# A change to a kernel

A Trainium2 kernel in Tile. Each change is traced through the code before it is run; then its result is given, and at the end why.

## The inputs

From the reference program:

~~~python
D_MODEL = 1024
BATCH = 1
SEQ = 1024
DEPTH = 1
DEC_BATCH = 1
DEC_SEQ = 512
PAST_LEN = 128
D_RNN = D_MODEL
RG_BLOCKS = 16
RG_BW = D_RNN // RG_BLOCKS
RG_C = 8.0
CONV_W = 4
CONV_LEFT = 2
HEAD_DIM = 64
HEADS_PER_GROUP = 8
ATT_GROUPS = ((128, 1), (512, 4), (2048, 16))
N_GROUPS = len(ATT_GROUPS)
ATT_W = N_GROUPS * HEADS_PER_GROUP * HEAD_DIM
ATT_OUT = HEADS_PER_GROUP * HEAD_DIM
ATT_BLOCK = 64
ROT_DIM = HEAD_DIM // 4
ROPE_THETA = 500000.0
D_FF = ((-(-8 * D_MODEL // 3) + 255) // 256) * 256
N_MOD = 6
EPS = 1e-6
NEG_INF = -1e30
IN_SPLITS = (D_RNN, 2 * D_RNN, 2 * D_RNN + ATT_W, 2 * D_RNN + 2 * ATT_W, 2 * D_RNN + 3 * ATT_W)
IN_COLS = 2 * D_RNN + 3 * ATT_W + 2 * D_MODEL
kernel_name = 'griffin_dilated_window_adaln_encoder'
_drawn_inputs = setup_inputs
def setup_inputs(seed: int = 0) -> dict:
    key = jax.random.key(seed)
    ks = jax.random.split(key, 24)
    def nrm(k, shape, s):
        return jax.random.normal(k, shape, jnp.float32) * s
    a0 = jax.random.uniform(ks[15], (DEPTH, 2, D_RNN), jnp.float32, minval=0.9, maxval=0.999)
    return {
        'x_prompt': nrm(ks[0], (BATCH, SEQ, D_MODEL), 1.0),
        'x_sample': nrm(ks[1], (DEC_BATCH, DEC_SEQ, D_MODEL), 1.0),
        'c_prompt': nrm(ks[2], (BATCH, D_MODEL), 1.0),
        'c_sample': nrm(ks[3], (DEC_BATCH, D_MODEL), 1.0),
        'w_ada': nrm(ks[4], (DEPTH, D_MODEL, N_MOD * D_MODEL), 0.5 * D_MODEL ** -0.5),
        'b_ada': nrm(ks[5], (DEPTH, N_MOD * D_MODEL), 0.01),
        'norm1_g': 1.0 + nrm(ks[6], (DEPTH, D_MODEL), 0.02),
        'w_in': nrm(ks[7], (DEPTH, D_MODEL, IN_COLS), D_MODEL ** -0.5),
        'conv_w': nrm(ks[8], (DEPTH, CONV_W, D_RNN), CONV_W ** -0.5),
        'conv_b': nrm(ks[9], (DEPTH, D_RNN), 0.01),
        'rg_wa': nrm(ks[10], (DEPTH, 2, RG_BLOCKS, RG_BW, RG_BW), RG_BW ** -0.5),
        'rg_ba': nrm(ks[11], (DEPTH, 2, RG_BLOCKS, RG_BW), 0.01),
        'rg_wx': nrm(ks[12], (DEPTH, 2, RG_BLOCKS, RG_BW, RG_BW), RG_BW ** -0.5),
        'rg_bx': nrm(ks[13], (DEPTH, 2, RG_BLOCKS, RG_BW), 0.01),
        'rg_lambda': jnp.log(a0) - jnp.log1p(-a0),
        'w_br_rnn': nrm(ks[16], (DEPTH, D_RNN, D_MODEL), D_RNN ** -0.5),
        'w_br_attn': nrm(ks[17], (DEPTH, ATT_OUT, D_MODEL), ATT_OUT ** -0.5),
        'w_out': nrm(ks[18], (DEPTH, D_MODEL, D_MODEL), D_MODEL ** -0.5),
        'norm2_g': 1.0 + nrm(ks[19], (DEPTH, D_MODEL), 0.02),
        'w_ffn_in': nrm(ks[20], (DEPTH, D_MODEL, 2 * D_FF), D_MODEL ** -0.5),
        'w_ffn_out': nrm(ks[21], (DEPTH, D_FF, D_MODEL), D_FF ** -0.5),
        'final_g': 1.0 + nrm(ks[22], (D_MODEL,), 0.02),
    }
def setup_inputs(seed=0):
    import zlib
    import numpy as np
    out = dict(_drawn_inputs(seed))
    spreads = {}
    factors = {'b_ada': 4.696,
     'norm1_g': 8.0,
     'conv_b': 8.0,
     'rg_ba': 41.61,
     'rg_bx': 37.085,
     'norm2_g': 8.0,
     'final_g': 8.057}
    for name, (base, spread) in spreads.items():
        noise = np.random.default_rng([zlib.crc32(name.encode()), seed]).standard_normal(out[name].shape)
        drawn = base * np.exp(spread * noise) if base else spread * noise
        out[name] = __import__('jax').numpy.asarray(drawn.astype(out[name].dtype))
    for name, factor in factors.items():
        out[name] = (out[name] * factor).astype(out[name].dtype)
    return out
~~~

## The kernel

This version passes the check below. Parts that the changes do not touch are left out, as marked.

~~~python
from collections import deque
from contextlib import ExitStack
import numpy as np
import concourse.bass as bass
import concourse.tile as tile
from concourse import mybir
# ... lines 7 to 12 stand in the diff
P = 128
D = 1024
KD = 8
SEQS = ((0, 1024), (1024, 512))
T = 1536
NCH = 3
CH = 512
NT = 12
NFF = 22
# ... lines 22 to 28 stand in the diff
    d = DILS[g]
    blocks, tiles = [], []
    if g == 2:
        for i in range(NT):
            blocks.append((P * i, P))
            tiles.append((P * i, P, 256 if i < 8 else 384, [(i, 0, P)]))
        return blocks, tiles
    for base, n in SEQS:
        L = n // d
        for r in range(d):
# ... lines 39 to 44 left out
            first = len(blocks)
# ... lines 46 to 60 left out
):
    nc = tc.nc
    v, s, g_, pe, sp = nc.vector, nc.scalar, nc.gpsimd, nc.tensor, nc.sync
    def dram(name, shape):
        if dbg is not None and name in dbg:
            return dbg[name]
        return tc.dram_tile(shape, F32, name=name)
# ... lines 68 to 70 left out
    mergd = dram("mergd", [KD, P, T])
    x1d = dram("x1d", [T, D])
    ffd = dram("ffd", [NFF, P, T])
    gtd = dram("gtd", [2, 2, D])
    if manual:
        ctx.enter_context(tc.manual_schedule())
    const = ctx.enter_context(tc.tile_pool(name="const", bufs=1))
    act1 = ctx.enter_context(tc.tile_pool(name="act1", bufs=6))
    wts = ctx.enter_context(tc.tile_pool(name="wts", bufs=2))
    tmp = ctx.enter_context(tc.tile_pool(name="tmp", bufs=2))
    psm = ctx.enter_context(tc.tile_pool(name="psm", bufs=4, space=PSUM))
    pss = ctx.enter_context(tc.tile_pool(name="pss", bufs=4, space=PSUM))
    def mmb():
        return psm.tile([P, CH], F32, tag="mm", name="mm")
# ... lines 85 to 91 stand in the diff
    side = deque()
    debt = [0.0]
    def drive(gen, rate=1.0):
        for _ in gen:
            debt[0] += rate
            while debt[0] >= 1.0:
                debt[0] -= 1.0
                if side:
                    side.popleft()()
# ... lines 101 to 109 left out
        def load(self, n):
            while self.nl < min(n, len(self.srcs)):
                t = self.pool.tile(self.shape, F32, tag=self.tags[0], bufs=self.rb, name="wraw")
                sp.dma_start(out=t, in_=self.srcs[self.nl])
                self.raws[self.nl] = t
                self.nl += 1
        def split(self, n):
            while self.ns < min(n, len(self.srcs)):
                t = self.raws.pop(self.ns)
                hi = self.pool.tile(self.shape, F32R, tag=self.tags[1], name="whi")
                lo = self.pool.tile(self.shape, F32R, tag=self.tags[2], name="wlo")
                split(t, hi, lo)
                self.parts[self.ns] = (hi, lo)
                self.ns += 1
        def get(self, i):
            self.load(i + 1)
            self.split(i + 1)
            return self.parts.pop(i)
        def ahead(self, i):
            self.load(i + 2)
            self.split(i + 2)
            self.load(i + 3)
    def split(t, hi, lo):
        s.copy(out=hi, in_=t)
        v.tensor_tensor(out=lo, in0=t, in1=hi.bitcast(F32), op=ALU.subtract)
    def mm3(ps, w, xs, nk, k0=0, first=True, last=True):
        hi, lo = w
# ... lines 137 to 143 left out
    def rstd(dst, ss, n):
# ... lines 145 to 147 left out
        s.sqrt(out=b, in_=a)
        v.reciprocal(out=dst, in_=b)
        v.tensor_tensor(out=b, in0=dst, in1=dst, op=ALU.mult)
        v.tensor_tensor(out=b, in0=b, in1=a, op=ALU.mult)
        v.tensor_scalar(out=b, in0=b, scalar1=-0.5, scalar2=1.5, op0=ALU.mult, op1=ALU.add)
        v.tensor_tensor(out=dst, in0=dst, in1=b, op=ALU.mult)
# ... lines 154 to 162 stand in the diff
            zorder.append(mgs.pop(0))
    zorder += mgs[:NR]
    for g in range(3):
        for j in range(4):
# ... lines 167 to 233 stand in the diff
        ps = mmb()
        W = (lambda k: hi[:, k], lambda k: lo[:, k])
        X = (lambda k: hh[:, k], lambda k: hl[:, k])
        half = nk // 2
        mm3(ps, W, X, half, last=False)
        yield None
        mm3(ps, W, X, nk, k0=half, first=False)
        yield ps
    zi = [0]
    def ztile(evac):
# ... lines 244 to 246 left out
        for cc in range(NCH):
            for ps in zgroup(w, cc):
                if ps is not None:
                    evac(ps, cc)
                if cc == 0 and ps is None:
                    zs.ahead(i)
                yield
    def zpair(*evacs):
# ... lines 255 to 261 stand in the diff
                        evacs[e](ps, cc)
                        if cc == 2 and e == 0:
                            zs.ahead(i)
                    yield
        zs.ahead(i + 1)
    mgi = [0]
    def mg_evac(i):
        def f(ps, cc):
            t = tmp.tile([P, CH], F32, tag="t2", name="gs")
            s.activation(out=t, in_=ps, func=AF.Sigmoid)
            g_.dma_start(out=gated[i, :, cc * CH:(cc + 1) * CH], in_=t)
        return f
    def mg_tile():
# ... lines 275 to 280 stand in the diff
        ta = pr.tile([P, 16], F32, name="ta")
        tb = pr.tile([P, 16], F32, name="tb")
        tu = pr.tile([P, 16], F32, name="tu")
        lam = vec[:, 88:104]
        v.tensor_scalar(out=ta, in0=lam, scalar1=-1.0, scalar2=None, op0=ALU.mult)
        v.tensor_tensor(out=tu, in0=ta, in1=lam, op=ALU.min)
# ... lines 287 to 301 left out
        def big(nm, dt=F32):
            return pr.tile([P, T], dt, tag="r", bufs=11, name=nm)
        def xr_evac(xp):
            def f(ps, cc):
                o = 2 + cc * CH if cc < 2 else 1028
                s.copy(out=xp[:, o:o + CH], in_=ps)
            return f
        def gr_evac(gg):
            def f(ps, cc):
                s.copy(out=gg[:, cc * CH:(cc + 1) * CH], in_=ps)
            return f
# ... lines 313 to 326 stand in the diff
            return hi, lo
        def rnn_side(j, xp, gwp):
            R = {}
            def conv():
                xc = R["xc"] = big("xc")
                cw = [vec[:, 16 + 4 * j + n:17 + 4 * j + n] for n in range(4)]
# ... lines 333 to 338 left out
            def csplit():
# ... lines 340 to 343 left out
            def gate(cc, dd):
# ... lines 345 to 356 left out
            def decay(dd):
                def f():
                    r, i = R[f"r{dd}"], R[f"i{dd}"]
                    a0 = R[f"a{dd}"] = big("a0")
                    s.activation(out=a0, in_=r, func=AF.Exp, scale=kk[:, 1, dd, j:j + 1])
                    s.activation(out=r, in_=r, func=AF.Tanh, scale=kk[:, 2, dd, j:j + 1])
                    g_.tensor_tensor(out=i, in0=i, in1=R["xc"], op=ALU.mult)
                    v.scalar_tensor_tensor(out=r, in0=a0, scalar=1.0, in1=r, op0=ALU.add, op1=ALU.mult)
                    v.tensor_scalar(out=a0, in0=r, scalar1=-1.0, scalar2=1.0, op0=ALU.mult, op1=ALU.add)
                    v.scalar_tensor_tensor(out=r, in0=a0, scalar=1.0, in1=r, op0=ALU.add, op1=ALU.mult)
                return f
            def roots():
                for dd in range(2):
                    s.sqrt(out=R[f"r{dd}"], in_=R[f"r{dd}"])
            def scan(dd):
                def f():
                    r, i, a0 = R[f"r{dd}"], R[f"i{dd}"], R[f"a{dd}"]
                    v.tensor_tensor(out=i, in0=i, in1=r, op=ALU.mult)
                    for b0, n in SEQS:
                        a_, u_, o_ = a0[:, b0:b0 + n], i[:, b0:b0 + n], r[:, b0:b0 + n]
                        if dd:
                            a_, u_, o_ = a_[:, ::-1], u_[:, ::-1], o_[:, ::-1]
                        v.tensor_tensor_scan(out=o_, data0=a_, data1=u_, initial=0.0, op0=ALU.mult, op1=ALU.add)
                return f
            def gelu():
                gg = R["gg"]
                s.activation(out=gg, in_=gg, func=AF.Gelu_apprx_tanh)
            def fin():
                e0 = R["r0"]
# ... lines 386 to 418 stand in the diff
    with ExitStack() as sc:
        pa = sc.enter_context(tc.tile_pool(name="pa", bufs=2))
        rp = pa.tile([P, 2, T], F32, name="rp", bufs=1)
        mk = pa.tile([P, 512], F32, name="mk", bufs=1)
        sp.dma_start(out=rp, in_=rope)
        sp.dma_start(out=mk, in_=mask)
# ... lines 425 to 431 left out
        def rope_evac(dst, d, scale):
            def f(ps, cc):
                t1 = pa.tile([P, CH], F32, tag="t1", name="t1")
                sh = pa.tile([P, CH], F32, tag="sh", name="sh")
                cols = slice(cc * CH, (cc + 1) * CH)
                v.scalar_tensor_tensor(out=t1, in0=ps, scalar=scale, in1=rp[:, 0, cols], op0=ALU.mult, op1=ALU.mult)
                v.stream_shuffle(sh, ps, SHUF)
                v.scalar_tensor_tensor(out=sh, in0=sh, scalar=scale, in1=rp[:, 1, cols], op0=ALU.mult, op1=ALU.mult)
                v.tensor_tensor(out=fold(dst, cc, d), in0=unf(t1, d), in1=unf(sh, d), op=ALU.add)
            return f
        def v_evac(dst, d):
            def f(ps, cc):
                s.copy(out=fold(dst, cc, d), in_=unf(ps, d))
            return f
        def att_side(g, j, qf, kf, vf):
# ... lines 447 to 453 left out
                def f():
                    ps = sdb()
                    n0 = order[lo]
                    w = blocks[n0][1]
                    for n in range(lo, hi):
                        o, w = blocks[order[n]]
                        pe.transpose(ps[:w, (n - lo) * P:(n - lo + 1) * P], vf[:, o:o + w], idt)
                    s.copy(out=vt[:w, lo:hi, :], in_=ps[:w, :(hi - lo) * P].rearrange("p (n m) -> p n m", m=P))
# ... lines 462 to 466 left out
            S = {}
# ... lines 468 to 544 left out
        for _ in range(NA):
            drive(mg_tile())
        drain()
    a2 = ctx.enter_context(ExitStack())
    act2 = a2.enter_context(tc.tile_pool(name="act2", bufs=4))
    def big2(nm, shape, dt=F32R):
# ... lines 551 to 589 stand in the diff
        def comb():
            S = {}
            def load(t):
                o3 = pc.tile([P, 3, 4, OW], F32, tag="o3", bufs=2, name="o3")
                for g in range(3):
                    d = DILS[g]
                    if t < 8:
                        src, tt = od[g][0:1024], t
                    else:
                        src, tt = od[g][1024:T], t - 8
# ... lines 600 to 603 left out
            def work(t):
                o3 = S[t]
# ... lines 606 to 620 left out
                v.reciprocal(out=w(11), in_=w(10))
                for g in range(3):
                    v.tensor_tensor(out=w(7 + g), in0=w(4 + g), in1=w(11), op=ALU.mult)
                full = [P, 4, 2, 64]
                for g in range(3):
# ... lines 626 to 633 stand in the diff
                cc = t // 4
                if t % 4 == 0:
                    att.append(big2("att", [P, 2, 4, CH]))
                ps = sdb()
                for j in range(4):
                    pe.transpose(ps[:, j * P:(j + 1) * P], a[:, j, :], idt)
                cols = slice((t % 4) * P, (t % 4 + 1) * P)
                ps3 = ps.rearrange("p (j m) -> p j m", j=4)
                hi = att[cc][:, 0, :, cols]
# ... lines 643 to 646 left out
            for i in range(NT + 2):
                def f(i=i):
                    if i >= 2:
                        tr(i - 2)
                    if i < NT:
                        work(i)
                        if i + 2 < NT:
                            load(i + 2)
# ... lines 655 to 661 stand in the diff
            rnn.append((rh, rl))
            def f(k):
                a = wts.tile([P, 2, CH], F32, tag="raw", name="rraw")
                sp.dma_start(out=a, in_=rnnd[k:k + 2, :, cc * CH:(cc + 1) * CH].rearrange("k p n -> p k n"))
                split(a, rh[:, k:k + 2], rl[:, k:k + 2])
# ... lines 667 to 677 left out
                rnn_load(cc)
        drive(last2(), 1.0)
    wo = []
    was = Stream([w_bra[j].rearrange("p (k m) -> p k m", k=KD) for j in range(KD)])
    with ExitStack() as sc:
# ... lines 683 to 690 stand in the diff
                r = []
                for e in range(2):
                    t = pb.tile([P, CH], F32, tag=f"g{e}", bufs=2, name="gt")
                    sp.dma_start(out=t, in_=gated[8 * e + j, :, cc * CH:(cc + 1) * CH])
                    r.append(t)
                gq.append(r)
        gload(0)
        gload(1)
        def mgroup(wa, wb, j, cc):
            gr, ga = gq.popleft()
            for ps in zgroup(wa, cc, rnn[cc]):
                if ps is not None:
                    v.tensor_tensor(out=gr, in0=ps, in1=gr, op=ALU.mult)
                yield
# ... lines 705 to 741 stand in the diff
        ms = Stream([mergd[:, :, t * P:(t + 1) * P].rearrange("k p n -> p k n") for t in range(NT)])
        def h2tiles(cc):
            pool, tag = (act1, "a") if cc == 0 else (act2, "b")
            h2.append(tuple(pool.tile([P, KD, CH], F32R, tag=tag, name=nm) for nm in ("h2h", "h2l")))
        gt1 = {}
        def wo_tile(t):
            q = 0 if t < 8 else 1
            if q not in gt1:
                gt1[q] = pw.tile([P, D], F32, tag="gt", name="gt1")
                sp.dma_start(out=gt1[q], in_=gtd[0, q:q + 1, :].partition_broadcast(P).rearrange("p a d -> p (a d)"))
            xin = pw.tile([P, D], F32, tag="xin", bufs=2, name="xin")
            sp.dma_start(out=xin, in_=x[t * P:(t + 1) * P, :])
            mh, ml = ms.get(t)
            pp = [mmb(), mmb()]
            for k in range(KD):
                wh, wl_ = wo[k // 4]
                kk_ = k % 4
                for (lt, w) in ((mh, wh), (mh, wl_), (ml, wh)):
                    for e in range(2):
                        pe.matmul(pp[e], lhsT=lt[:, k], rhs=w[:, kk_, e * CH:(e + 1) * CH],
# ... lines 762 to 768 stand in the diff
                v.tensor_tensor(out=pp[e], in0=pp[e], in1=gt1[q][:, cols], op=ALU.mult)
                v.tensor_tensor(out=xin[:, cols], in0=pp[e], in1=xin[:, cols], op=ALU.add)
                s.activation(out=pp[e], in_=xin[:, cols], func=AF.Square, accum_out=st[:, 2 * t + e:2 * t + e + 1])
            g_.dma_start(out=x1d[t * P:(t + 1) * P, :], in_=xin)
            v.tensor_tensor(out=st[:, 2 * t:2 * t + 1], in0=st[:, 2 * t:2 * t + 1], in1=st[:, 2 * t + 1:2 * t + 2],
                            op=ALU.add)
            xs = pw.tile([P, D], F32, tag="xs", name="xs")
            rstd(st[:, 48:49], st[:, 2 * t:2 * t + 1], 1)
            v.tensor_scalar(out=xs, in0=xin, scalar1=st[:, 48:49], scalar2=None, op0=ALU.mult)
            def f():
# ... lines 779 to 781 left out
                cols = slice((t % 4) * P, (t % 4 + 1) * P)
                for b in range(2):
                    ps = sdb()
                    tt = tmp.tile([P, 4, P], F32, tag="t2", name="tt")
# ... lines 786 to 788 left out
                    for n in range(4):
                        k = 4 * b + n
                        s.activation(out=tt[:, n], in_=ps[:, n * P:(n + 1) * P], func=AF.Identity,
                                     scale=AB[:, 2, q, k:k + 1], bias=AB[:, 3, q, k:k + 1])
                    hi = h2[cc][0][:, 4 * b:4 * b + 4, cols]
                    v.tensor_copy(out=hi, in_=tt)
                    v.tensor_tensor(out=h2[cc][1][:, 4 * b:4 * b + 4, cols], in0=tt, in1=hi.bitcast(F32),
# ... lines 796 to 803 stand in the diff
        sg = {}
        def fg_evac(ps, cc):
            sg[cc] = pf.tile([P, CH], F32, tag="sg", bufs=4, name="sg")
            s.activation(out=sg[cc], in_=ps, func=AF.Silu)
        def fu_evac(i, ps, cc):
# ... lines 809 to 816 left out
        def ffn_in():
            w2 = [fis.get(0), fis.get(1)]
            for cc in range(NCH):
                for e in range(2):
                    yield from grp(w2[e], cc, e, 0)
            for i in range(2, 2 * NFF):
                w = fis.get(i)
                for cc in range(NCH):
# ... lines 825 to 841 stand in the diff
            if q not in gt2:
# ... lines 843 to 881 stand in the diff
def cols(a):
    return np.ascontiguousarray(a.reshape(-1, KD, P).transpose(2, 0, 1)).reshape(P, -1)
def layouts(i):
    i = {k: np.asarray(a) for k, a in i.items()}
    w_ada, b_ada = i["w_ada"][0], i["b_ada"][0]
    o = {}
# ... lines 888 to 901 stand in the diff
    o["w_brb"] = tiled(i["w_br_attn"][0])
    o["w_out"] = i["w_out"][0].reshape(KD, P, D)
    fi = tiled(i["w_ffn_in"][0])
    o["w_fi"] = np.ascontiguousarray(np.stack([fi[:NFF], fi[NFF:]], 1)).reshape(2 * NFF, P, D)
    o["w_fo"] = i["w_ffn_out"][0].reshape(NFF, P, D)
# ... lines 907 to 930 left out
def kernel(**inputs):
# ... lines 932 to 936 left out
    for name in _INS:
        a = np.ascontiguousarray(host[name])
        arrays[f"in_{name}_dram"] = a
        args.append(nc.dram_tensor(f"in_{name}_dram", a.shape, mybir.dt.from_np(a.dtype), kind="ExternalInput").ap())
    for i, (shape, dtype) in enumerate(_OUTS):
        dt = mybir.dt.from_np(np.dtype(dtype))
        args.append(nc.dram_tensor(f"out_{i}_dram", shape, dt, kind="ExternalOutput").ap())
# ... lines 944 to 947 left out
~~~

## The check

Each version is built for the chip and then run in the instruction-level simulator with its race detector on. The run must end, and the outputs must be finite and agree with the reference within bounds. A version can fail by a data race, a semaphore race, a deadlock, NaN or inf, wrong values, a read of memory that it has not written, or a refusal by the build. The simulator fills memory that was never written with NaN and refuses most reads of bytes that still belong to an earlier tile. Tile gives a tile its slot at its first write; tiles of one tag take their slots in the order in which the code first writes them, while other ready work may be reordered; a deadlock over slots is found when the kernel is built.

## Change 1, to the kernel above

~~~diff
--- before.py
+++ after.py
@@ -7,6 +7,7 @@
 from concourse._compat import with_exitstack
 F32 = mybir.dt.float32
 F32R = mybir.dt.float32r
+BF16 = mybir.dt.bfloat16
 AF = mybir.ActivationFunctionType
 ALU = mybir.AluOpType
 PSUM = bass.MemoryType.PSUM
@@ -22,7 +23,7 @@
 EPS = 1e-6
 DILS = (1, 4, 16)
 BIG = 1e30
-NFILL, NR, NA = 5, 3, 3
+FILL, NR, NA = (1, 3, 5), 3, 3
 OW = 132
 SHUF = list(range(8, 16)) + list(range(8)) + list(range(16, 32))
 def att_plan(g):
@@ -85,7 +86,7 @@
     def sdb():
         return pss.tile([P, CH], F32, tag="sd", name="sd")
     idt = const.tile([P, P], F32, name="idt")
-    vec = const.tile([P, 136], F32, name="vec")
+    vec = const.tile([P, 144], F32, name="vec")
     AB = const.tile([P, 4, 2, KD], F32, name="AB")
     mod = const.tile([P, 4, 2, KD], F32, name="mod")
     st = const.tile([P, 64], F32, name="st")
@@ -154,9 +155,8 @@
     sp.dma_start(out=vec, in_=vecs)
     sp.dma_start(out=idt, in_=ident)
     h = []
-    zorder = []
     mgs = list(range(52, 68))
-    FILL = (1, 2, 3, 4, 5, 6, 7)[:NFILL]
+    zorder = [mgs.pop(0), mgs.pop(0)]
     for j in range(KD):
         zorder += [j, 8 + j]
         if j in FILL:
@@ -167,67 +167,109 @@
             zorder += [16 + 4 * g + j, 28 + 4 * g + j, 40 + 4 * g + j]
     zorder += mgs[NR:]
     zs = Stream([w_in[i].rearrange("p (k m) -> p k m", k=KD) for i in zorder])
-    with ExitStack() as sc:
-        p0 = sc.enter_context(tc.tile_pool(name="p0", bufs=1))
-        ct = p0.tile([P, KD, 2], F32, name="ct")
-        b1 = p0.tile([2, 2 * D], F32, name="b1")
-        mr = p0.tile([2, 2 * D], F32, name="mr")
-        sp.dma_start(out=ct, in_=cT)
-        s.activation(out=ct, in_=ct, func=AF.Silu)
-        xt = []
-        mps = [mmb() for _ in range(4)]
-        def loadx(t):
-            a = p0.tile([P, D], F32, tag="x", bufs=8, name="xt")
-            sp.dma_start(out=a, in_=x[t * P:(t + 1) * P, :])
-            xt.append(a)
+    p0s = ctx.enter_context(ExitStack())
+    p0 = p0s.enter_context(tc.tile_pool(name="p0", bufs=1))
+    ct = p0.tile([P, KD, 2], F32, name="ct")
+    cb = p0.tile([P, 2, D], F32, name="cb")
+    b1 = p0.tile([2, D], F32, name="b1")
+    mr = p0.tile([2, D], F32, name="mr")
+    sp.dma_start(out=ct, in_=cT)
+    sp.dma_start(out=cb, in_=c.partition_broadcast(P))
+    s.activation(out=ct, in_=ct, func=AF.Silu)
+    s.activation(out=cb, in_=cb, func=AF.Silu)
+    xt = []
+    def loadx(t):
+        a = p0.tile([P, D], F32, tag="x", bufs=8, name="xt")
+        sp.dma_start(out=a, in_=x[t * P:(t + 1) * P, :])
+        xt.append(a)
+    def norm_chunk(cc):
+        for t in range(4 * cc, 4 * cc + 4):
+            jk = p0.tile([P, D], BF16, tag="jk", name="jk")
+            s.activation(out=jk, in_=xt[t], func=AF.Square, accum_out=st[:, t:t + 1])
+        rstd(st[:, 16 + 4 * cc:20 + 4 * cc], st[:, 4 * cc:4 * cc + 4], 4)
+        for t in range(4 * cc, 4 * cc + 4):
+            v.tensor_scalar(out=xt[t], in0=xt[t], scalar1=st[:, 16 + t:17 + t], scalar2=None, op0=ALU.mult)
+    mps = [mmb(), mmb()]
+    sh1, sc1 = {}, {}
+    def ada_load(hf):
+        for n in range(4):
+            a = p0.tile([P, 2, CH], F32, tag="wc", bufs=3, name="wc")
+            sp.dma_start(out=a, in_=w_ada1[hf, n].rearrange("p (k m) -> p k m", k=2))
+            sc1[hf, n] = a
+            a = p0.tile([P, D], F32, tag="ws", bufs=3, name="ws")
+            sp.dma_start(out=a, in_=w_ada2[4 * hf + n])
+            sh1[4 * hf + n] = a
+            yield
+    def ada_pe(hf, n):
+        for k in range(2):
+            pe.matmul(mps[hf][:2, :], lhsT=ct[:, 2 * n + k, :], rhs=sc1[hf, n][:, k, :],
+                      start=(n == 0 and k == 0), stop=(n == 3 and k == 1))
+    def ada_dve(n):
+        for q in range(2):
+            jk = tmp.tile([P, D], BF16, tag="t2", name="jk")
+            v.tensor_tensor_reduce(out=jk, in0=sh1[n], in1=cb[:, q, :], scale=1.0, scalar=0.0,
+                                   op0=ALU.mult, op1=ALU.add, accum_out=AB[:, 1, q, n:n + 1])
+    def ada_done(hf):
+        r = slice(hf * CH, (hf + 1) * CH)
+        kr = slice(4 * hf, 4 * hf + 4)
+        v.tensor_tensor(out=mr[:, r], in0=mps[hf][:2, :], in1=b1[:, r], op=ALU.add)
+        mt = sdb()
+        for n in range(4):
+            pe.transpose(mt[:, 2 * n:2 * n + 2], mr[:, (4 * hf + n) * P:(4 * hf + n + 1) * P], idt[:2, :2])
+        m1 = mt[:, :8].rearrange("p (k q) -> p q k", q=2)
+        g1 = vec[:, kr].unsqueeze(1).to_broadcast([P, 2, 4])
+        bs = vec[:, 104 + 4 * hf:108 + 4 * hf].unsqueeze(1).to_broadcast([P, 2, 4])
+        v.scalar_tensor_tensor(out=AB[:, 0, :, kr], in0=m1, scalar=1.0, in1=g1, op0=ALU.add, op1=ALU.mult)
+        v.tensor_tensor(out=AB[:, 1, :, kr], in0=AB[:, 1, :, kr], in1=bs, op=ALU.add)
+    def h_tiles():
+        h.append(tuple(act1.tile([P, KD, CH], F32R, tag="a", name=nm) for nm in ("hh", "hl")))
+    def h_tr(cc, k):
+        ps = sdb()
+        for t in range(4):
+            pe.transpose(ps[:, t * P:(t + 1) * P], xt[4 * cc + t][:, k * P:(k + 1) * P], idt)
+        return ps
+    def h_ev(cc, k, ps):
+        hh, hl = h[cc]
+        q = 0 if cc < 2 else 1
+        tt = p0.tile([P, CH], F32, tag="ht", bufs=3, name="ht")
+        s.activation(out=tt, in_=ps, func=AF.Identity, scale=AB[:, 0, q, k:k + 1], bias=AB[:, 1, q, k:k + 1])
+        v.tensor_copy(out=hh[:, k], in_=tt)
+        v.tensor_tensor(out=hl[:, k], in0=tt, in1=hh[:, k].bitcast(F32), op=ALU.subtract)
+    for t in range(4):
+        loadx(t)
+    sp.dma_start(out=b1, in_=b_ada1)
+    for _ in ada_load(0):
+        pass
+    h_tiles()
+    norm_chunk(0)
+    for n in range(4):
+        ada_pe(0, n)
+        ada_dve(n)
+    tps = [h_tr(0, k) for k in range(3)]
+    ada_done(0)
+    zs.load(2)
+    tps.append(h_tr(0, 3))
+    for k in range(4):
+        h_ev(0, k, tps[k])
+    zs.split(2)
+    for _ in ada_load(1):
+        pass
+    for n in range(4, 12):
+        loadx(n)
+    def p0_rest():
+        for n in range(4):
+            ada_pe(1, n)
+            ada_dve(4 + n)
+        tps = [h_tr(0, k) for k in range(4, 7)]
+        ada_done(1)
+        tps.append(h_tr(0, 7))
+        for k in range(4, 8):
+            h_ev(0, k, tps[k - 4])
+    def h_chunk(cc):
+        h_tiles()
+        norm_chunk(cc)
         for k in range(KD):
-            wt = p0.tile([P, 2 * D], F32, tag="wa", bufs=2, name="wa")
-            sp.dma_start(out=wt, in_=w_ada1[k])
-            if k < 4:
-                loadx(k)
-            for n in range(4):
-                pe.matmul(mps[n][:2, :], lhsT=ct[:, k, :], rhs=wt[:, n * CH:(n + 1) * CH],
-                          start=(k == 0), stop=(k == KD - 1))
-        sp.dma_start(out=b1, in_=b_ada1)
-        zs.load(2)
-        for t in range(4, NT):
-            loadx(t)
-        def norm_chunk(cc):
-            for t in range(4 * cc, 4 * cc + 4):
-                jk = p0.tile([P, D], F32, tag="jk", name="jk")
-                s.activation(out=jk, in_=xt[t], func=AF.Square, accum_out=st[:, t:t + 1])
-            rstd(st[:, 16 + 4 * cc:20 + 4 * cc], st[:, 4 * cc:4 * cc + 4], 4)
-            for t in range(4 * cc, 4 * cc + 4):
-                v.tensor_scalar(out=xt[t], in0=xt[t], scalar1=st[:, 16 + t:17 + t], scalar2=None, op0=ALU.mult)
-        norm_chunk(0)
-        for n in range(4):
-            v.tensor_tensor(out=mr[:, n * CH:(n + 1) * CH], in0=mps[n][:2, :], in1=b1[:, n * CH:(n + 1) * CH],
-                            op=ALU.add)
-        mt = sdb()
-        for n in range(16):
-            pe.transpose(mt[:, 2 * n:2 * n + 2], mr[:, n * P:(n + 1) * P], idt[:2, :2])
-        m1 = mt[:, :32].rearrange("p (a k q) -> p a q k", a=2, q=2)
-        g1 = vec[:, 0:KD].unsqueeze(1).to_broadcast([P, 2, KD])
-        v.scalar_tensor_tensor(out=AB[:, 0], in0=m1[:, 1], scalar=1.0, in1=g1, op0=ALU.add, op1=ALU.mult)
-        v.tensor_copy(out=AB[:, 1], in_=m1[:, 0])
-        def h_chunk(cc):
-            hh = act1.tile([P, KD, CH], F32R, tag="a", name="hh")
-            hl = act1.tile([P, KD, CH], F32R, tag="a", name="hl")
-            q = 0 if cc < 2 else 1
-            for k in range(KD):
-                ps = sdb()
-                for t in range(4):
-                    pe.transpose(ps[:, t * P:(t + 1) * P], xt[4 * cc + t][:, k * P:(k + 1) * P], idt)
-                tt = p0.tile([P, CH], F32, tag="ht", bufs=3, name="ht")
-                s.activation(out=tt, in_=ps, func=AF.Identity, scale=AB[:, 0, q, k:k + 1], bias=AB[:, 1, q, k:k + 1])
-                v.tensor_copy(out=hh[:, k], in_=tt)
-                v.tensor_tensor(out=hl[:, k], in0=tt, in1=hh[:, k].bitcast(F32), op=ALU.subtract)
-            h.append((hh, hl))
-        zs.split(1)
-        for cc in range(NCH):
-            if cc:
-                norm_chunk(cc)
-            h_chunk(cc)
+            h_ev(cc, k, h_tr(cc, k))
     def zgroup(w, cc, xs=None, nk=KD):
         hh, hl = xs if xs is not None else h[cc]
         hi, lo = w
@@ -255,7 +297,16 @@
         i = zi[0]
         zi[0] += 2
         w = [zs.get(i), zs.get(i + 1)]
-        for cc in range(NCH):
+        gs = [zgroup(w[e], 0) for e in range(2)]
+        for e in range(2):
+            next(gs[e])
+        p0_rest()
+        h_chunk(1)
+        for e in range(2):
+            evacs[e](next(gs[e]), 0)
+            yield
+        h_chunk(2)
+        for cc in range(1, NCH):
             for e in range(2):
                 for ps in zgroup(w[e], cc):
                     if ps is not None:
@@ -275,6 +326,9 @@
         i = mgi[0]
         mgi[0] += 1
         yield from ztile(mg_evac(i))
+    drive(zpair(mg_evac(0), mg_evac(1)))
+    mgi[0] = 2
+    p0s.close()
     with ExitStack() as sc:
         pr = sc.enter_context(tc.tile_pool(name="pr", bufs=1))
         kk = pr.tile([P, 3, 2, KD], F32, name="kk")
@@ -313,14 +367,14 @@
         gparts = []
         zero = tmp.tile([P, 4, P], F32, tag="t2", name="zero")
         v.memset(zero, 0.0)
-        for i in range(2):
+        for i in range(1):
             gparts.append([pr.tile([P, 4, P], F32R, name=f"g{nm}{i}") for nm in ("hi", "lo")])
             for a in gparts[i]:
                 v.tensor_copy(out=a, in_=zero)
         def gw_load(j):
-            a = pr.tile([P, 4, 64], F32, tag="graw", bufs=1, name="graw")
+            a = pr.tile([P, 4, 64], F32, tag="graw", bufs=2, name="graw")
             sp.dma_start(out=a, in_=gw[j])
-            hi, lo = gparts[j % 2]
+            hi, lo = gparts[0]
             for e in range(2):
                 r = slice(64 * e, 64 * e + 64)
                 split(a[r], hi[r, :, r], lo[r, :, r])
@@ -386,33 +440,35 @@
                 v.tensor_tensor(out=e0, in0=e0, in1=R["r1"], op=ALU.add)
                 v.tensor_tensor(out=e0, in0=e0, in1=R["gg"], op=ALU.mult)
                 g_.dma_start(out=rnnd[j], in_=e0)
-            nop = lambda: None
-            front = [conv, nop, csplit, nop]
-            for cc in range(NCH):
-                for dd in range(2):
-                    front.append(gate(cc, dd))
-            back = [decay(0), decay(1), nop, roots, gelu, scan(0), scan(1), fin]
-            return R, front, back
-        for j in range(KD):
-            gwp = gw_load(j)
+            gates = [lambda cc=cc, dd=dd: gate(cc, dd)() for cc in range(NCH) for dd in range(2)]
+            return R, conv, csplit, gates, decay(0), decay(1), roots, gelu, scan(0), scan(1), fin
+        def nop():
+            pass
+        def seq(*fs):
+            return lambda: [f() for f in fs]
+        prev = None
+        for j in range(KD + 1):
+            if prev:
+                _, _, _, ga, d0, d1, rt, ge, s0, s1, fi = prev
+                side.extend([nop, ga[0], ga[1], ga[2], ga[3], seq(ga[4], ga[5])])
+            if j == KD:
+                side.extend([nop, d0, d1, nop, seq(rt, ge), s0, s1, fi])
+                break
             xp = pr.tile([P, T + 8], F32, tag="xp", name="xp")
             for o, n in ((0, 2), (1026, 2), (1540, 1)):
                 g_.memset(xp[:, o:o + n], 0.0)
-            gg = []
-            R, front, back = rnn_side(j, xp, gwp)
-            if j == 0:
-                gg.append(big("gg"))
-                drive(zpair(xr_evac(xp), gr_evac(gg[0])), 1.5)
+            drive(ztile(xr_evac(xp)))
+            gwp = gw_load(j)
+            cur = rnn_side(j, xp, gwp)
+            gg = cur[0]["gg"] = big("gg")
+            if prev:
+                side.extend([cur[1], d0, d1, cur[2], seq(rt, ge), seq(s0, s1, fi)])
             else:
-                drive(ztile(xr_evac(xp)), 1.5)
-            side.extend(front)
-            if j:
-                gg.append(big("gg"))
-                drive(ztile(gr_evac(gg[0])), 1.5)
-            R["gg"] = gg[0]
-            side.extend(back)
+                side.extend([nop, cur[1], nop, cur[2]])
+            drive(ztile(gr_evac(gg)))
+            prev = cur
             if j in FILL:
-                drive(mg_tile(), 1.5)
+                drive(mg_tile())
         for _ in range(NR):
             drive(mg_tile())
         drain()
@@ -551,39 +607,39 @@
         return act2.tile(shape, dt, tag="b", name=nm)
     att = []
     rnn = []
-    def ada_side():
-        sl = big2("ada", [P, 4, D], F32)
-        sp.dma_start(out=sl[:, 0:2, :], in_=c.partition_broadcast(P))
-        s.activation(out=sl[:, 0:2, :], in_=sl[:, 0:2, :], func=AF.Silu)
+    def ada_slots(sl, first, last):
+        def start():
+            sp.dma_start(out=sl[:, 0:2, :], in_=c.partition_broadcast(P))
+            s.activation(out=sl[:, 0:2, :], in_=sl[:, 0:2, :], func=AF.Silu)
+            load(8 * first)
+            load(8 * first + 1)
         def load(n):
-            sp.dma_start(out=sl[:, 2 + n % 2, :], in_=w_ada2[n])
+            sp.dma_start(out=sl[:, 2 + n % 2, :], in_=w_ada2[8 + n])
         def ttr(n, q):
             def f():
-                jk = tmp.tile([P, D], mybir.dt.bfloat16, tag="t2", name="jk")
+                jk = tmp.tile([P, D], BF16, tag="t2", name="jk")
                 v.tensor_tensor_reduce(out=jk, in0=sl[:, 2 + n % 2, :], in1=sl[:, q, :], scale=1.0, scalar=0.0,
                                        op0=ALU.mult, op1=ALU.add, accum_out=mod[:, n // 8, q, n % 8:n % 8 + 1])
-                if q and n + 2 < 32:
+                if q and n + 2 < 8 * last:
                     load(n + 2)
             return f
+        def bias():
+            bb = vec[:, 112:144].rearrange("p (a k) -> p a k", k=KD)
+            for q in range(2):
+                v.tensor_tensor(out=mod[:, first:last, q], in0=mod[:, first:last, q], in1=bb[:, first:last], op=ALU.add)
+        return [start] + [ttr(n, q) for n in range(8 * first, 8 * last) for q in range(2)] + [bias]
+    def gate_rows(i, m):
+        ps = sdb()
+        pe.transpose(ps[:16, :P], mod[:, m].rearrange("p a k -> p (a k)"), idt)
+        gt = tmp.tile([16, P], F32, tag="t2", name="gt")
+        s.copy(out=gt, in_=ps[:16, :P])
+        g_.dma_start(out=gtd[i].rearrange("q (k p) -> (q k) p", p=P), in_=gt)
+    def ada_second():
         def done():
-            bb = vec[:, 104:136].rearrange("p (a k) -> p a k", k=KD)
-            for q in range(2):
-                v.tensor_tensor(out=mod[:, :, q], in0=mod[:, :, q], in1=bb, op=ALU.add)
             g2 = vec[:, 8:16].unsqueeze(1).to_broadcast([P, 2, KD])
             v.scalar_tensor_tensor(out=AB[:, 2], in0=mod[:, 2], scalar=1.0, in1=g2, op0=ALU.add, op1=ALU.mult)
             v.tensor_copy(out=AB[:, 3], in_=mod[:, 1])
-            for i, m in enumerate((0, 3)):
-                ps = sdb()
-                pe.transpose(ps[:16, :P], mod[:, m].rearrange("p a k -> p (a k)"), idt)
-                gt = tmp.tile([16, P], F32, tag="t2", name="gt")
-                s.copy(out=gt, in_=ps[:16, :P])
-                g_.dma_start(out=gtd[i].rearrange("q (k p) -> (q k) p", p=P), in_=gt)
-        load(0)
-        load(1)
-        for n in range(32):
-            for q in range(2):
-                side.append(ttr(n, q))
-        side.append(done)
+        return ada_slots(big2("ada", [P, 4, D], F32), 0, 3) + [done, lambda: gate_rows(0, 0)]
     with ExitStack() as sc:
         pc = sc.enter_context(tc.tile_pool(name="pc", bufs=2))
         sm8 = pc.tile([P, 12, 16], F32, name="sm8", bufs=1)
@@ -626,8 +682,8 @@
                     o = o3[:, g, :, 0:P].rearrange("p j (e m) -> p j e m", e=2)
                     v.tensor_tensor(out=o, in0=o, in1=w(7 + g).unsqueeze(3).to_broadcast(full), op=ALU.mult)
                 a = pc.tile([P, 4, P], F32, tag="at", bufs=2, name="at")
-                g_.tensor_tensor(out=a, in0=o3[:, 0, :, 0:P], in1=o3[:, 1, :, 0:P], op=ALU.add)
-                g_.tensor_tensor(out=a, in0=a, in1=o3[:, 2, :, 0:P], op=ALU.add)
+                v.tensor_tensor(out=a, in0=o3[:, 0, :, 0:P], in1=o3[:, 1, :, 0:P], op=ALU.add)
+                v.tensor_tensor(out=a, in0=a, in1=o3[:, 2, :, 0:P], op=ALU.add)
                 S[t] = a
             def tr(t):
                 a = S.pop(t)
@@ -655,7 +711,7 @@
                 side.append(f)
         comb()
         while mgi[0] < 14:
-            drive(mg_tile(), 0.5)
+            drive(mg_tile(), 0.8)
         def rnn_load(cc):
             rh = act1.tile([P, KD, CH], F32R, tag="a", name="rh")
             rl = act1.tile([P, KD, CH], F32R, tag="a", name="rl")
@@ -683,8 +739,7 @@
         pb = sc.enter_context(tc.tile_pool(name="pb", bufs=2))
         wbs = Stream([w_brb[j].rearrange("p (k m) -> p k m", k=4) for j in range(KD)], pool=pb, shape=(P, 4, P), rb=1)
         gq = deque()
-        glist = [(j, cc) for j in range(KD - 2) for cc in range(NCH)] + \
-                [(j, cc) for cc in range(NCH) for j in (KD - 2, KD - 1)]
+        glist = [(j + e, cc) for j in range(0, KD, 2) for cc in range(NCH) for e in range(2)]
         def gload(n):
             if n < KD * NCH:
                 j, cc = glist[n]
@@ -705,37 +760,49 @@
             for ps in zgroup(wb, cc, (att[cc][:, 0], att[cc][:, 1]), 4):
                 if ps is not None:
                     v.tensor_tensor(out=ga, in0=ps, in1=ga, op=ALU.mult)
-                    g_.tensor_tensor(out=gr, in0=gr, in1=ga, op=ALU.add)
-                    g_.dma_start(out=mergd[j, :, cc * CH:(cc + 1) * CH], in_=gr)
+                    t = tmp.tile([P, CH], F32, tag="t2", name="mo")
+                    g_.tensor_tensor(out=t, in0=gr, in1=ga, op=ALU.add)
+                    g_.dma_start(out=mergd[j, :, cc * CH:(cc + 1) * CH], in_=t)
                 yield
         def wo_load():
-            for hf in range(2):
-                hi = act1.tile([P, 4, D], F32R, tag="a", name="woh")
-                lo = act1.tile([P, 4, D], F32R, tag="a", name="wol")
-                wo.append((hi, lo))
-                for k in range(4):
-                    def f(hf=hf, k=k, hi=hi, lo=lo):
-                        a = wts.tile([P, D], F32, tag="raw", name="woraw")
-                        sp.dma_start(out=a, in_=w_out[4 * hf + k])
-                        split(a, hi[:, k], lo[:, k])
-                    side.append(f)
+            raws = deque()
+            def load(k):
+                a = wts.tile([P, D], F32, tag="raw", name="woraw")
+                sp.dma_start(out=a, in_=w_out[k])
+                raws.append(a)
+            def f(k):
+                if k % 4 == 0:
+                    wo.append(tuple(act1.tile([P, 4, D], F32R, tag="a", name=nm) for nm in ("woh", "wol")))
+                hi, lo = wo[k // 4]
+                split(raws.popleft(), hi[:, k % 4], lo[:, k % 4])
+                if k + 2 < KD:
+                    load(k + 2)
+            load(0)
+            load(1)
+            for k in range(KD):
+                side.append(lambda k=k: f(k))
         def merge():
+            ww = {}
             for n, (j, cc) in enumerate(glist):
-                if n == 0 or (j, cc) == (j, 0):
-                    w = was.get(j), wbs.get(j)
-                    ww[j] = w
-                yield from mgroup(*ww[j], j, cc)
-                if cc == 0 and j < KD - 1:
-                    was.ahead(j)
-                    wbs.ahead(j)
-                gload(n + 2)
-                if (j, cc) == (KD - 1, 1):
+                if cc == 0:
+                    ww[j] = was.get(j), wbs.get(j)
+                if n == len(glist) - 3:
                     while side:
                         side.popleft()()
+                if cc == 2 and j % 2 == 0:
+                    was.load(j + 4)
+                    wbs.load(j + 3)
+                yield from mgroup(*ww[j], j, cc)
+                gload(n + 2)
+                if cc == 2:
+                    was.split(j + 3)
+                    was.load(j + 4)
+                    wbs.split(j + 3)
+                    wbs.load(j + 4)
+                if n == len(glist) - 3:
                     wo_load()
-        ww = {}
-        ada_side()
-        drive(merge(), 0.9)
+        side.extend(ada_second())
+        drive(merge(), 0.7)
     h2 = []
     with ExitStack() as sc:
         pw = sc.enter_context(tc.tile_pool(name="pw", bufs=1))
@@ -762,7 +829,7 @@
                                   start=(k == 0 and lt is mh and w is wh), stop=(k == KD - 1 and lt is ml))
                 if k == 1:
                     ms.ahead(t)
-                if k in (3, 6):
+                if k == KD - 1:
                     yield
             for e in range(2):
                 cols = slice(e * CH, (e + 1) * CH)
@@ -796,8 +863,16 @@
                                     op=ALU.subtract)
             side.append(f)
             yield
+        while side:
+            side.popleft()()
         for t in range(NT):
-            drive(wo_tile(t), 0.51 if t else 3.0)
+            for n, _ in enumerate(wo_tile(t)):
+                if n == 0 and side:
+                    side.popleft()()
+    ffs = Stream([ffd[2 * n:2 * n + 2, :, cc * CH:(cc + 1) * CH].rearrange("k p n -> p k n")
+                  for cc in range(NCH) for n in range(NFF // 2)], shape=(P, 2, CH))
+    fos = Stream([w_fo[2 * n:2 * n + 2].rearrange("k p n -> p k n")
+                  for cc in range(NCH) for n in range(NFF // 2)], pool=act1, shape=(P, 2, D), raw="a", hi="a", lo="a")
     fis = Stream([w_fi[i].rearrange("p (k m) -> p k m", k=KD) for i in range(2 * NFF)])
     with ExitStack() as sc:
         pf = sc.enter_context(tc.tile_pool(name="pf", bufs=1))
@@ -825,17 +900,24 @@
                     yield from grp(w, cc, i % 2, i // 2)
                     if cc == 0:
                         fis.ahead(i)
-        drive(ffn_in())
+                if i == 2:
+                    while side:
+                        side.popleft()()
+                    side.extend(ada_slots(act1.tile([P, 4, D], F32, tag="a", name="ada"), 3, 4))
+                    side.append(lambda: gate_rows(1, 3))
+                if i == 2 * NFF - 3:
+                    fos.load(2)
+                    fos.split(1)
+                if i == 2 * NFF - 2:
+                    ffs.load(2)
+            ffs.split(1)
+        drive(ffn_in(), 0.7)
     a2.close()
     with ExitStack() as sc:
         po = sc.enter_context(tc.tile_pool(name="po", bufs=1))
         fgb = po.tile([P, D], F32, name="fgb")
         sp.dma_start(out=fgb, in_=final_g.partition_broadcast(P))
         gt2 = {}
-        ffs = Stream([ffd[2 * n:2 * n + 2, :, cc * CH:(cc + 1) * CH].rearrange("k p n -> p k n")
-                      for cc in range(NCH) for n in range(NFF // 2)], shape=(P, 2, CH))
-        fos = Stream([w_fo[2 * n:2 * n + 2].rearrange("k p n -> p k n")
-                      for cc in range(NCH) for n in range(NFF // 2)], pool=act1, shape=(P, 2, D), raw="a", hi="a", lo="a")
         n = 0
         for cc in range(NCH):
             q = 0 if cc < 2 else 1
@@ -843,39 +925,58 @@
                 gt2[q] = po.tile([P, D], F32, tag="gt", name="gt2")
                 sp.dma_start(out=gt2[q], in_=gtd[1, q:q + 1, :].partition_broadcast(P).rearrange("p a d -> p (a d)"))
             pp = [[(mmb if t < 2 else sdb)() for e in range(2)] for t in range(4)]
+            xin = [po.tile([P, D], F32, tag="xin", bufs=4, name="xo") for t in range(4)]
+            xs = [po.tile([P, D], F32, tag="xs", bufs=4, name="xs") for t in range(4)]
+            for t in range(4):
+                g_.dma_start(out=xin[t], in_=x1d[(4 * cc + t) * P:(4 * cc + t + 1) * P, :])
             for kp in range(NFF // 2):
                 fh, fl = ffs.get(n)
                 wh, wl_ = fos.get(n)
-                for k2 in range(2):
-                    k = 2 * kp + k2
-                    for t in range(4):
+                for t in range(4):
+                    for k2 in range(2):
+                        k = 2 * kp + k2
                         cols = slice(t * P, (t + 1) * P)
                         for (lt, w) in ((fh, wh), (fh, wl_), (fl, wh)):
                             for e in range(2):
                                 pe.matmul(pp[t][e], lhsT=lt[:, k2, cols], rhs=w[:, k2, e * CH:(e + 1) * CH],
                                           start=(k == 0 and lt is fh and w is wh), stop=(k == NFF - 1 and lt is fl))
-                    if k2 == 0:
+                    if t == 0:
                         ffs.ahead(n)
                         fos.ahead(n)
                 n += 1
-            for t in range(4):
-                tt = 4 * cc + t
-                xin = po.tile([P, D], F32, tag="xin", bufs=2, name="xo")
-                xs = po.tile([P, D], F32, tag="xs", name="xs")
-                sp.dma_start(out=xin, in_=x1d[tt * P:(tt + 1) * P, :])
+            last = cc == NCH - 1
+            def scale(t):
                 for e in range(2):
                     cols = slice(e * CH, (e + 1) * CH)
-                    v.tensor_tensor(out=xs[:, cols], in0=pp[t][e], in1=gt2[q][:, cols], op=ALU.mult)
-                v.tensor_tensor(out=xin, in0=xin, in1=xs, op=ALU.add)
-                s.activation(out=xs, in_=xin, func=AF.Square, accum_out=st[:, tt:tt + 1])
-                rstd(st[:, 16 + tt:17 + tt], st[:, tt:tt + 1], 1)
-                v.scalar_tensor_tensor(out=xin, in0=xin, scalar=st[:, 16 + tt:17 + tt], in1=fgb, op0=ALU.mult,
-                                       op1=ALU.mult)
+                    v.tensor_tensor(out=xs[t][:, cols], in0=pp[t][e], in1=gt2[q][:, cols], op=ALU.mult)
+            def post(t):
+                tt = 4 * cc + t
+                a = xin[t]
+                for e in range(2):
+                    cols = slice(e * CH, (e + 1) * CH)
+                    v.tensor_tensor(out=a[:, cols], in0=a[:, cols], in1=xs[t][:, cols], op=ALU.add)
+                    s.activation(out=xs[t][:, cols], in_=a[:, cols], func=AF.Square,
+                                 accum_out=st[:, 8 * e + t:8 * e + t + 1])
+                v.tensor_tensor(out=st[:, 16 + t:17 + t], in0=st[:, t:t + 1], in1=st[:, 8 + t:9 + t], op=ALU.add)
+                rstd(st[:, 20 + t:21 + t], st[:, 16 + t:17 + t], 1)
                 if tt < 8:
                     dst = y_prompt[0, tt * P:(tt + 1) * P, :]
                 else:
                     dst = y_sample[0, (tt - 8) * P:(tt - 7) * P, :]
-                g_.dma_start(out=dst, in_=xin)
+                for e in range(2):
+                    cols = slice(e * CH, (e + 1) * CH)
+                    v.scalar_tensor_tensor(out=a[:, cols], in0=a[:, cols], scalar=st[:, 20 + t:21 + t],
+                                           in1=fgb[:, cols], op0=ALU.mult, op1=ALU.mult)
+                    (sp if last else g_).dma_start(out=dst[:, cols], in_=a[:, cols])
+            if last:
+                for t in range(4):
+                    scale(t)
+                    post(t)
+            else:
+                for t in range(4):
+                    scale(t)
+                for t in range(4):
+                    post(t)
 def tiled(w, m=P):
     k, n = w.shape
     return np.ascontiguousarray(w.reshape(k // P, P, n // m, m).transpose(2, 1, 0, 3)).reshape(n // m, P, (k // P) * m)
@@ -888,14 +989,16 @@
     o["x"] = np.concatenate([i["x_prompt"][0], i["x_sample"][0]], 0)
     o["c"] = np.concatenate([i["c_prompt"], i["c_sample"]], 0)
     o["cT"] = np.ascontiguousarray(o["c"].reshape(2, KD, P).transpose(2, 1, 0))
-    o["w_ada1"] = np.ascontiguousarray(w_ada[:, :2 * D].reshape(KD, P, 2 * D))
-    o["w_ada2"] = np.ascontiguousarray(w_ada[:, 2 * D:].T.reshape(32, P, D))
-    o["b_ada1"] = np.ascontiguousarray(np.broadcast_to(b_ada[:2 * D], (2, 2 * D)))
+    sc1 = w_ada[:, D:2 * D].reshape(4, 2, P, 2, CH).transpose(3, 0, 2, 1, 4)
+    o["w_ada1"] = np.ascontiguousarray(sc1).reshape(2, 4, P, D)
+    rest = np.concatenate([w_ada[:, :D], w_ada[:, 2 * D:]], 1)
+    o["w_ada2"] = np.ascontiguousarray(rest.T.reshape(40, P, D))
+    o["b_ada1"] = np.ascontiguousarray(np.broadcast_to(b_ada[D:2 * D], (2, D)))
     rb = np.stack([i["rg_ba"][0], i["rg_bx"][0]], 1).reshape(4, D)
     conv_w = i["conv_w"][0].reshape(4, KD, P).transpose(2, 1, 0).reshape(P, 32)
     o["vecs"] = np.concatenate([
         cols(i["norm1_g"][0]), cols(i["norm2_g"][0]), conv_w, cols(i["conv_b"][0]),
-        cols(rb), cols(i["rg_lambda"][0]), cols(b_ada[2 * D:].reshape(4, D))], 1)
+        cols(rb), cols(i["rg_lambda"][0]), cols(b_ada[:D]), cols(b_ada[2 * D:].reshape(4, D))], 1)
     o["final_g"] = i["final_g"]
     o["w_in"] = tiled(i["w_in"][0])
     o["w_bra"] = tiled(i["w_br_rnn"][0])
~~~

### Trace

1. Diff, in order.
 - `BF16` alias. `FILL=(1,3,5)`. `vec` grows to 144 columns.
 - `zorder` now starts with two merge-gate tiles.
 - The first phase is rebuilt: pool `p0`, tags `x`, `jk`, `wc`, `ws`, `ht`; PSUM tags `mm`, `sd`; `AB[:,0]`, `AB[:,1]`.
 - `zpair` runs the rest of that phase between its halves, and `p0s.close()` follows.
 - One `gparts` pair with two `graw` buffers. The RNN side work is re-pipelined over 11 `r` slots.
 - The ada work is split in two, using `big2` and later `act1`.
 - `comb` adds move to the vector engine.
 - Merge order, its streams and `wo_load` change. `wo_tile` yields less often.
 - `ffs`/`fos` are prefetched inside `ffn_in`.
 - Final phase: `xin`/`xs` get 4 buffers each, and `st` columns change.
 - Host layouts of `w_ada1`, `w_ada2`, `b_ada1`, `vecs` change.

2. Does `p0` fit? Bytes per partition: ct 64, cb 8192, b1 4096, mr 4096, x 32768, jk 2048, wc 12288, ws 12288, ht 6144, which sum to 81984. Outside it: act1 6×16384=98304, wts 6×4096=24576, t2 4096, const 512+576+256+256+256=1856. The total is 210816. The Trainium skill's SBUF page gives about 208 KiB usable, 212992 bytes. About 2,000 bytes remain; the `rstd` scratch is not printed and handles at most four columns here. The final scope needs 40 KiB beside about 126 KiB and is not near the limit.

3. Do the host layouts match? `sc1` has axes (hf, n, p, k, m), with input row n·256+k·128+p. `ct[:, 2*n+k]` holds the same rows, so scale columns hf·512+m come out in `mps[hf]`. `rest` rows 0..7 are the shift columns and 8..39 are everything past 2D, read as `w_ada2[8 + n]`. `vecs` counts 8+8+32+8+32+16=104, then shift bias 104..111 and the others 112..143. `bs` and `bb` read exactly those ranges. `b_ada1` is the scale bias, matching `mr`.

4. Are `AB[:,0]` and `AB[:,1]` ready per half? `ada_dve(n)` for n=0..3 writes `AB[:,1,q,n]`. `ada_done(0)` adds the bias on columns 0..3 and writes scale columns 0..3, then `h_ev(0,0..3)` reads them. Columns 4..7 are written by `p0_rest` before `h_ev(0,4..7)`. The transpose output [P,(k q)] viewed as q,k is [P,2,4], matching its operands. No column is read early.

5. Does the first phase lock up over slots? In `wc` with 3 buffers, the fourth load needs only `ada_pe(0,0)`, whose inputs were loaded earlier. `wc(1,3)` needs `ada_pe(1,0)`, which sits behind two half groups on TensorE. Those need `h_ev(0,0..3)` and `zs.split(2)`, whose raw loads precede `ada_load(1)` on the queue. `loadx(8)` needs the last `h_tr(0,7)`, and everything that needs was loaded before it. In PSUM tag `mm` the first writes are mps[0], two groups, mps[1]: four tiles in four slots. In tag `sd` there are three transposes plus `mt`, then `h_tr(0,3)` can take the slot freed by `mt`, whose readers need none of the later tiles. No cycle appears.

6. Do suspended groups stay correct? `zgroup(w[e],0)` stops after k=0..3 with `last=False`. The tiles are two separate banks, so `mps[1]` and later starts cannot clear their bits. `next(gs[e])` then returns the `ps` after k=4..7, and those `hh[:,k]` are written by `p0_rest`. `h[1]` and `h[2]` exist before cc=1 and cc=2.

7. Does the weight stream follow `zorder`? The order is 52,53,0,8,1,9,54,… `zpair` takes 0 and 1. Its `ahead` calls split index 2 and load index 3 only after w[0]'s final matmuls. The loop then takes x_j, g_j and a fill tile at 1,3,5. Merge-gate count: 2+3+3+3=11, then up to 14, leaving 2 as before, 16 in all.

8. Can `gw_load(j)` overwrite the single `gparts` before the previous gates use it? `ztile` yields 2×3=6 times at rate 1.0. The list `[nop, ga0, ga1, ga2, ga3, seq]` has 6 items. The preceding gr drive also pops its 6 items (4 at j=0), so the queue is empty before each extend. Debt stays 0 with rates of 1.0. All gates of j-1 are therefore issued before `gw_load(j)`, and the tile dependency orders the overwrite. `gelu` reads `gg` one trip later, when it is complete. At j=8, 6+8=14 items meet 18 yields plus `drain()`.

9. Do 11 `r` slots suffice? At `csplit` of j the current tiles are xc, gg and, taking the unprinted split as two tiles, hi and lo: 4. The previous ones are gg, two r, two i, two a: 7; its xc went after both decays. The total is 11. Before that, `d1` gives at most 10. The unprinted `conv` and `csplit` lines are unchanged.

10. Merge streams. n=4 is (0,2): `was.load(4)` loads raws 2,3; after the group `split(3)` splits index 2 into the slot of w0. n=5: `split(4)` takes index 3 and loads 4. n=10 is (2,2): load(6), split(5). n=17 (5,2): split(8). `wbs` has one raw: each `load` follows a split or is already satisfied. By n=21, (7,1), the 1+48+1+1+1=52 ada items are issued. `wo_load` follows, when rnn[0] and rnn[1] are free: four slots for four `wo` tiles. The pending `wo` splits are flushed before `wo_tile(0)`.

11. Could `ffn_in` read `h2` before the last side function? One item remains, for t=11. With rate 0.7 the two cc=0 groups already make debt at least 1.4 even at one yield each, so it is issued before cc=2. `h2[0]` is complete by then.

12. `act1` in the FFN: h2[0] takes 2 and ada 1, and its 19 items drain well before i=41. Then raw0, raw1, hi0, lo0 bring the count to 6 of 6. `ffs.load(2)` at i=42 reads ffd rows 0..3, written at i≤7, and comes after `fis.ahead(42)` has split all 44. `gtd[1]` is written before `gt2` loads. `mod[:,3]` is not read before its own bias.

13. Final phase: `pp` uses all 8 banks, and `scale` frees them before the next chunk in code order. `st` columns 0..3, 8..11, 16..19, 20..23 do not overlap. The bf16 `jk` outputs in SBUF are dead, and each accumulator is fp32.

14. Weighing: no printed line gives a certain fault. The riskiest new access is the overwrite of the only `gparts`; it is closed by 6 yields against 6 queued items and `gwp = gw_load(j)` standing after `drive(ztile(xr_evac(xp)))`. What remains is the margin of about 2,000 bytes in `p0` and unprinted helper lines. The forecast is that the version passes.

Verdict before the run: it passes the check (chance of passing: 80 in 100).

### Result

The version passed the check.

## Why change 1 passed

A near version deadlocked:

~~~text
DeadlockException: Deadlock detected!
Tile wraw_13985 (needed by I-13986, InstDMACopy from kernel.py::114) is waiting for a slot of tag 'raw' of pool 'wts' (bufs=2); all of that tag's slots are held by wraw_13760, wraw_13766.
Tile xs_13747 (needed by I-13755, InstTensorScalarPtr from kernel.py::844) is waiting for a slot of tag 'xs' (without tag= or offset=, a tile's tag is its name) of pool 'pw' (bufs=1); all of that tag's slots are held by xs_13654.
If the tiles on a line above must be live at the same time, raise bufs= for their tag or give some of them another tag.
  line 1047, in kernel: with tile.TileContext(nc) as tc:
~~~

From that version to this one:

~~~diff
--- before.py
+++ after.py
@@ -830,5 +830,5 @@
                 if k == 1:
                     ms.ahead(t)
-                if k in (1, 4):
+                if k == KD - 1:
                     yield
             for e in range(2):
@@ -868,5 +868,5 @@
         for t in range(NT):
             for n, _ in enumerate(wo_tile(t)):
-                if n == 0 and len(side) > 1:
+                if n == 0 and side:
                     side.popleft()()
     ffs = Stream([ffd[2 * n:2 * n + 2, :, cc * CH:(cc + 1) * CH].rearrange("k p n -> p k n")
~~~

The easiest break is the one `xs` slot at the end of `wo_tile`. `xs` has `bufs=1`, and its readers, the transposes, sit in the deferred `f`. The passing loop has `if n == 0 and side:`, and the first yield comes before `xs` is written, so f(t-1) is issued before xs(t). After t=11 only f(11) remains, and no later `xs` waits for it.

The near version used `len(side) > 1`, which leaves f(10) and f(11) queued after the loop. xs(11) on the vector engine then waits for f(10), whose code comes only inside `drive(ffn_in(), 0.7)`, behind the first FFN matmuls. Those need the low parts from `split`, whose subtract is behind the write of xs(11) on the vector queue: a cycle.

The message fits. `xs_13747` waits for `xs_13654`. The held `wraw_13760` and `wraw_13766` come just after instruction I-13755, as `fis.get(0), fis.get(1)` would. `wraw_13985` is likely the third FFN weight. The message names no tile index, so t=10 and t=11 are inferred from the ids and code. The rule is from the code and the message: a slot's last reader must not be queued behind work that needs the next writer. The yield position alone was not run.

On a chip. No chip run of this version is shown, and a pass in the simulator leaves that open.

The trace in hindsight. The forecast was right. Recounted: 81984 bytes in `p0`, 210816 in total, 52 ada items before `wo_load`, and 19 in the FFN all agree. The nearest step is 11: it saw that one item remains for t=11, but asked only whether `h2` was complete, not whether `xs` with `bufs=1` could be rewritten. Its count of one is what keeps the kernel safe, though the trace did not say so; two left over is the near version's deadlock. The result settles the margin of about 2,000 bytes of step 2, and step 9's 11 slots, which rested on the unprinted `csplit` and `conv` lines. Step 2 also rested on the unprinted `rstd` scratch.

To carry over. When a change alters how many deferred closures stay queued past a loop, check each single-buffered tile they read: the closure, the last leftovers included, must not sit behind work that needs the next write of that tag or what is queued behind that write on the waiting engine.
